# A change to a kernel

A Trainium2 kernel in Tile for eight cores. Each change is traced through the code before it is run; then its result is given, and at the end why.

## The inputs

From the reference program:

~~~python
D_MODEL = 1024
BATCH = 1
SEQ = 512
DEPTH = 1
D_MIX = D_MODEL
C_CONV = D_MIX // 4
C_POOL = D_MIX // 4
C_ATTN = D_MIX - C_CONV - C_POOL
DIFF_HEADS = 4
DIFF_HEAD_DIM = C_ATTN // (2 * DIFF_HEADS)
CONV_WIDTH = 31
POOL_WINDOWS = (2, 4, 8, 16)
POOL_GROUP = C_POOL // len(POOL_WINDOWS)
N_IN = 2 * C_CONV + C_POOL + 3 * C_ATTN
N_EXPERT_GROUPS = 4
EXPERTS_PER_GROUP = 4
N_EXPERTS = N_EXPERT_GROUPS * EXPERTS_PER_GROUP
D_EXPERT = D_MODEL // 4
MOE_TOP_K = 2
ATTN_BLOCK = 128
NORM_EPS = 1e-6
kernel_name = "hymba_conv_pool_diffattn_hmoe"
_drawn_inputs = setup_float32
def setup_float32(seed: int = 0) -> dict:
    key = jax.random.key(0)
    ks = iter(jax.random.split(key, 40))
    L = DEPTH
    def nrm(shape, scale):
        return jax.random.normal(next(ks), shape, jnp.float32) * scale
    def gain(shape):
        return 1.0 + nrm(shape, 0.02)
    return {
        "x": nrm((BATCH, SEQ, D_MODEL), 1.0),
        "attn_norm_g": gain((L, D_MODEL)),
        "w_in": nrm((L, D_MODEL, N_IN), D_MODEL ** -0.5),
        "conv_w": nrm((L, CONV_WIDTH, C_CONV), CONV_WIDTH ** -0.5),
        "conv_b": nrm((L, C_CONV), 0.02),
        "conv_ln_g": gain((L, C_CONV)),
        "conv_ln_b": nrm((L, C_CONV), 0.02),
        "conv_pw_w": nrm((L, C_CONV, C_CONV), C_CONV ** -0.5),
        "conv_pw_b": nrm((L, C_CONV), 0.02),
        "pool_w": nrm((L, len(POOL_WINDOWS), POOL_GROUP, POOL_GROUP), POOL_GROUP ** -0.5),
        "pool_scale": gain((L, C_POOL)),
        "q_norm_g": gain((L, DIFF_HEAD_DIM)),
        "k_norm_g": gain((L, DIFF_HEAD_DIM)),
        "lambda_q1": nrm((L, DIFF_HEAD_DIM), 0.1),
        "lambda_k1": nrm((L, DIFF_HEAD_DIM), 0.1),
        "lambda_q2": nrm((L, DIFF_HEAD_DIM), 0.1),
        "lambda_k2": nrm((L, DIFF_HEAD_DIM), 0.1),
        "attn_sub_norm_g": gain((L, 2 * DIFF_HEAD_DIM)),
        "w_out": nrm((L, D_MIX, D_MODEL), D_MIX ** -0.5),
        "ffn_norm_g": gain((L, D_MODEL)),
        "router_g_w": nrm((L, D_MODEL, N_EXPERT_GROUPS), D_MODEL ** -0.5),
        "router_g_b": nrm((L, N_EXPERT_GROUPS), 0.01),
        "router_e_w": nrm((L, D_MODEL, N_EXPERTS), D_MODEL ** -0.5),
        "router_e_b": nrm((L, N_EXPERTS), 0.01),
        "w_gate": nrm((L, N_EXPERTS, D_MODEL, D_EXPERT), D_MODEL ** -0.5),
        "w_up": nrm((L, N_EXPERTS, D_MODEL, D_EXPERT), D_MODEL ** -0.5),
        "w_down": nrm((L, N_EXPERTS, D_EXPERT, D_MODEL), D_EXPERT ** -0.5),
    }
def setup_float32(seed=0):
    import zlib
    import numpy as np
    out = dict(_drawn_inputs(seed))
    spreads = {}
    factors = {'conv_b': 4.198,
     'conv_ln_g': 26.146,
     'conv_ln_b': 25.375,
     'conv_pw_b': 18.929,
     'pool_scale': 21.121,
     'q_norm_g': 5.093,
     'k_norm_g': 4.612,
     'lambda_k1': 2.715,
     'attn_sub_norm_g': 17.171,
     'router_g_b': 64.0,
     'router_e_b': 54.403,
     'ffn_norm_g': 7.729}
    for name, (base, spread) in spreads.items():
        noise = np.random.default_rng([zlib.crc32(name.encode()), seed]).standard_normal(out[name].shape)
        drawn = base * np.exp(spread * noise) if base else spread * noise
        out[name] = __import__('jax').numpy.asarray(drawn.astype(out[name].dtype))
    for name, factor in factors.items():
        out[name] = (out[name] * factor).astype(out[name].dtype)
    return out
def setup_inputs():
    return {k: jnp.asarray(v).astype(jnp.bfloat16) for k, v in setup_float32(0).items()}
~~~

## The kernel

This version passes the check below. Parts that the changes do not touch are left out, as marked.

~~~python
import numpy as np
import ml_dtypes
import concourse.bass as bass
from concourse import mybir
BF = mybir.dt.bfloat16
F32 = mybir.dt.float32
FR = mybir.dt.float32r
AF = mybir.ActivationFunctionType
ALU = mybir.AluOpType
AX = mybir.AxisListType
ET = mybir.EngineType
EPS = 1e-6
NEG = -1.0e30
MESH = ("core_a", "core_b", "hbm")
def input_shard_spec():
    return {
        "w_gate": (None, MESH, None, None),
        "w_up": (None, MESH, None, None),
        "w_down": (None, MESH, None, None),
    }
def _core_constants():
    c = np.zeros((8, 128, 132), np.float32)
# ... lines 23 to 41 left out
def _sum_selectors():
    s = np.zeros((128, 8, 128), np.float32)
    for R in range(8):
        for i in range(16):
            for j in range(4):
                for h in range(2):
                    s[R * 16 + i, j * 2 + h, h * 64 + 16 * j + i] = 1.0
    return s.astype(ml_dtypes.bfloat16)
def kernel(tc, ins, outs):
# ... lines 51 to 56 left out
    GROUPS = [list(range(8))]
# ... lines 58 to 61 left out
    ):
        def psum(tag, bufs, dtype=F32, shape=None):
            return pp.tile(shape or [128, 512], dtype, name=tag, tag=tag, bufs=bufs)
        def split(name, shape, src, eng=None):
            hi = sb.tile(shape, BF, name=name + "_h")
            lo = sb.tile(shape, BF, name=name + "_l")
            nc.scalar.copy(hi[:], src)
            (eng or nc.vector).tensor_tensor(lo[:], src, hi[:], ALU.subtract)
            return hi, lo
        early = tc.sbuf_pool(name="ea", bufs=1)
        ea = early.__enter__()
        x_sb = [ea.tile([128, 1024], BF, name=f"x{i}") for i in range(4)]
        wqkv = ea.tile([128, 8, 256], BF, name="wqkv")
        wcp = sb.tile([128, 8, 768], BF, name="wcp")
        x_own = sb.tile([128, 1024], BF, name="x_own")
        ident = sb.tile([128, 128], BF, name="ident")
        identf = sb.tile([128, 128], F32, name="identf")
        cst = sb.tile([128, 132], F32, name="cst")
        va = sb.tile([128, 128], BF, name="va")
        vb = sb.tile([128, 128], BF, name="vb")
        vec = sb.tile([128, 128], BF, name="vec")
        sgate = sb.tile([16, 256], BF, name="sgate")
        sel = sb.tile([128, 8, 128], BF, name="sel")
        w_out = sb.tile([128, 8, 1024], BF, name="w_out")
        w_pw = sb.tile([128, 2, 256], BF, name="w_pw")
        w_pool = sb.tile([128, 2, 128], BF, name="w_pool")
        wr = sb.tile([128, 8, 20], BF, name="wr")
        rb = sb.tile([64, 20], BF, name="rb")
        wg = [sb.tile([128, 8, 256], BF, name=f"wg{e}") for e in range(2)]
        wu = [sb.tile([128, 8, 256], BF, name=f"wu{e}") for e in range(2)]
        e1_out = sb.tile([128, 8, 64], F32, name="e1_out")
        hfa = [sb.tile([128, 8, 4, 64], BF, name=f"hfa{i}") for i in range(2)]
        gat = sb.tile([16, 8, 64], BF, name="gat")
        rs = [sb.tile([128, 4, 256], BF, name=f"rs{c}") for c in range(4)]
        fin = [sb.tile([128, 8, 128], BF, name=f"fin{c}") for c in range(4)]
# ... lines 97 to 118 left out
        for n, nm in enumerate(("lambda_q1", "lambda_k1", "lambda_q2", "lambda_k2")):
# ... lines 120 to 125 left out
        for at, nm in ((78, "conv_b"), (80, "conv_ln_g"), (82, "conv_ln_b"), (84, "conv_pw_b"), (86, "pool_scale")):
# ... lines 127 to 143 left out
        tabs = ea.tile([128, 512], F32, name="tabs")
        epst = sb.tile([128, 1], F32, name="epst")
        ones_bf = sb.tile([128, 128], BF, name="ones_bf")
        ones_f = sb.tile([128, 128], F32, name="ones_f")
        eps64 = sb.tile([128, 2, 128], BF, name="eps64")
        epsf = sb.tile([128, 128], F32, name="epsf")
        blkr = sb.tile([128, 128], FR, name="blkr")
        identr = sb.tile([128, 128], FR, name="identr")
        blk = sb.tile([128, 128], F32, name="blk")
        shift = sb.tile([128, 128], BF, name="shift")
        xT = sb.tile([128, 8, 544], BF, name="xT")
        gA = sb.tile([128, 8], F32, name="gA")
        gB = sb.tile([128, 16], F32, name="gB")
        vecT = sb.tile([128, 128], F32, name="vecT")
        wh = ea.tile([128, 8, 256], BF, name="wh")
        wl = ea.tile([128, 8, 256], BF, name="wl")
        wf = ea.tile([128, 8, 128], F32, name="wf")
        st = sb.tile([128, 5, 4], F32, name="st")
        d1 = ea.tile([128, 544], F32, name="d1")
        dg = ea.tile([128, 512], BF, name="dg")
        eps2 = sb.tile([128, 1], F32, name="eps2")
        v_sb = ea.tile([128, 4, 128], FR, name="v_sb")
        qh = ea.tile([128, 512], BF, name="qh")
        ql = ea.tile([128, 512], BF, name="ql")
        kh = ea.tile([128, 2, 2, 256], BF, name="kh")
        o_sb = sb.tile([128, 512], F32, name="o_sb")
        hw = ea.tile([128, 8, 96], F32, name="hw")
        rown = sb.tile([128, 96], F32, name="rown")
        cw = sb.tile([128, 62], BF, name="cw")
        diag = [sb.tile([128, 31, 128], BF, name=f"diag{h}") for h in range(2)]
        p0 = ea.tile([128, 2, 96], F32, name="p0")
        sA = ea.tile([128, 2, 96], F32, name="sA")
        sB = ea.tile([128, 2, 96], F32, name="sB")
        sC = ea.tile([128, 2, 96], F32, name="sC")
        sD = ea.tile([128, 2, 96], F32, name="sD")
        dsum = sb.tile([128, 2, 64], F32, name="dsum")
        hTo = [sb.tile([128, 8, 96], BF, name=f"hTo{q}") for q in range(2)]
        cen = sb.tile([128, 256], F32, name="cen")
        yb, xc, ec, mixP, mixC = (sb.tile([128, 2, 64], F32, name=n) for n in ("yb", "xc", "ec", "mixP", "mixC"))
        xq = sb.tile([128, 2, 64], BF, name="xq")
        rl = sb.tile([128, 64], F32, name="rl")
        oa = sb.tile([128, 4, 64], F32, name="oa")
        oq = sb.tile([128, 4, 64], BF, name="oq")
        ol = sb.tile([128, 256], F32, name="ol")
        mixA = sb.tile([128, 4, 64], F32, name="mixA")
        mixA2 = [sb.tile([128, 4, 64], BF, name=f"mixA{q}") for q in range(2)]
        mixP2 = [sb.tile([128, 2, 64], BF, name=f"mixP{q}") for q in range(2)]
        mixC2 = [sb.tile([128, 2, 64], BF, name=f"mixC{q}") for q in range(2)]
        sc = [sb.tile([128, 2, 64], BF, name=f"sc{q}") for q in range(2)]
        dpl = [sb.tile([128, 2, 64], BF, name=f"dpl{q}") for q in range(2)]
        gpid = nc.gpsimd.partition_id()
        tpid = nc.tensor.partition_id()
        with tc.collective(
            replica_groups=GROUPS,
            shared_outs=[e1_out[:], hfa[0][:], hfa[1][:], gat[:]] + [r[:] for r in rs] + [f[:] for f in fin],
            sems=12,
        ) as cc:
            sm = cc.sems
            def send(at, dst, src, **pat):
                inc = cc.remote_dma_broadcast_einops(dst, src, remote_sem=sm[at], **pat)
                cc.wait_inc(sm[at], inc, acquire=[dst])
            qk = [None, None]
            zv = psum("acc", 1)
            oT = None
            def cols(t, n, w):
                return t.rearrange("p (k o) -> p k o", o=1).to_broadcast([128, n, w])
            trs = {}
            def xpose(i):
                trs[i] = psum("tr", 2, BF, [128, 8, 128])
                for k in range(8):
                    nc.tensor.transpose(trs[i][:, k, :], x_sb[i][:, 128 * k:128 * k + 128], ident[:])
            def xevac(i):
                nc.vector.tensor_copy(xT[:, :, 32 + 128 * i:160 + 128 * i], trs[i][:])
            gram = {}
            def fill(n):
                f = psum("ms", 2)
                for _ in range(n):
                    nc.tensor.matmul(f[:, 0:128], lhsT=warm[:, 0:128], rhs=warm[:, 0:128], start=True, stop=True)
            def rowsum_mm(i):
                if i == 0:
                    gram[0] = psum("mm", 3)
                xs = slice(32 + 128 * i, 160 + 128 * i)
                for k in range(8):
                    nc.tensor.matmul(gram[0][:, 128 * i:128 * i + 128], lhsT=xT[:, k, xs], rhs=xT[:, k, xs], start=(i == 0 and k == 0), stop=(k == 7), skip_group_check=True)
            def rowsum(i):
                nc.vector.tensor_tensor_reduce(dg[:, 128 * i:128 * i + 128], gram[0][:, 128 * i:128 * i + 128], ident[:], 1.0, 1024.0 * EPS, ALU.mult, ALU.add, st[:, 0, i:i + 1])
            def qkproj(h, ks=range(8)):
                if 0 in ks:
                    qk[h] = psum("mm", 3)
                for k in ks:
                    for q, w in enumerate((wh, wl)):
                        nc.tensor.matmul(qk[h][:, 0:256], lhsT=w[:, k, 0:128], rhs=xT[:, k, 32 + 256 * h:288 + 256 * h], start=(k == 0 and q == 0), stop=(k == 7 and q == 1))
            def vproj(q, i):
                for k in range(8):
                    nc.tensor.matmul(zv[:, 128 * i:128 * i + 128], lhsT=xT[:, k, 32 + 128 * i:160 + 128 * i], rhs=(wh, wl)[q][:, k, 128:256], start=(q == 0 and i == 0 and k == 0), stop=(q == 1 and k == 7), skip_group_check=True)
            def vout(i):
                nc.vector.tensor_scalar(v_sb[:, i, :], zv[:, 128 * i:128 * i + 128], st[:, 2, i:i + 1], None, op0=ALU.mult)
            nrm = {}
            def qknorm_a(h):
                sq = wk.tile([128, 256], FR, name="sq")
                nc.scalar.activation(sq[:], qk[h][:, 0:256], AF.Square)
                ssm = psum("ms", 2)
                nc.tensor.matmul(ssm[:, 0:256], lhsT=blkr[:], rhs=sq[:], start=True, stop=False)
                for q in range(2):
                    nc.tensor.matmul(ssm[:, 0:256], lhsT=eps64[:, q, :], rhs=dg[:, 256 * h:256 * h + 256], start=False, stop=(q == 1))
                rr = wk.tile([128, 256], F32, name="rr")
                nc.scalar.activation(rr[:], ssm[:, 0:256], AF.Ln, bias=eps2[:], scale=1.0 / 64)
                nc.scalar.activation(rr[:], rr[:], AF.Exp, scale=-0.5)
                nrm[h] = rr
            def qknorm_b(h):
                hs = slice(256 * h, 256 * h + 256)
                qn = wk.tile([128, 256], F32, name="qn")
                nc.vector.scalar_tensor_tensor(qn[:], qk[h][:, 0:256], gB[:, 8:9], nrm[h][:], ALU.mult, ALU.mult)
                nc.scalar.copy(qh[:, hs], qn[:])
                nc.vector.tensor_tensor(ql[:, hs], qn[:], qh[:, hs], ALU.subtract)
            def qknorm_c(h):
                hs = slice(256 * h, 256 * h + 256)
                ksp = psum("ms", 2)
                nc.tensor.matmul(ksp[:, 0:256], lhsT=shift[:], rhs=qh[:, hs], start=True, stop=True)
                nc.tensor.matmul(ksp[:, 256:512], lhsT=shift[:], rhs=ql[:, hs], start=True, stop=True, skip_group_check=True)
                nc.scalar.copy(kh[:, :, h, :], ksp[:].rearrange("p (q t) -> p q t", q=2))
            def vrstd():
                nc.scalar.activation(st[:, 2, :], st[:, 0, :], AF.Ln, scale=1.0 / 1024)
                nc.scalar.activation(st[:, 2, :], st[:, 2, :], AF.Exp, scale=-0.5)
            def diag_rows():
                for i in range(4):
                    nc.gpsimd.tensor_scalar(d1[:, 32 + 128 * i:160 + 128 * i], identf[:], st[:, 0, i:i + 1], None, op0=ALU.mult)
            att = {}
            def att_s(i):
                n = 128 * (i + 1)
                S = psum("mm", 3)
                khf = kh[:].rearrange("p q h t -> p q (h t)")
                qs = slice(128 * i, 128 * i + 128)
                nc.tensor.matmul(S[:, 0:n], lhsT=qh[:, qs], rhs=khf[:, 0, 0:n], start=True, stop=False)
                nc.tensor.matmul(S[:, 0:n], lhsT=qh[:, qs], rhs=khf[:, 1, 0:n], start=False, stop=False)
                nc.tensor.matmul(S[:, 0:n], lhsT=ql[:, qs], rhs=khf[:, 0, 0:n], start=False, stop=True)
                ss = wk.tile([128, 512], F32, name="ss")
                mx = wk.tile([128, 4], F32, name="mx", bufs=4)
                nc.vector.tensor_tensor_reduce(ss[:, 0:n], S[:, 0:n], tabs[:, 512 - n:512], 1.0, 3.0e38, ALU.add, ALU.min, mx[:, 0:1])
                P = wk.tile([128, 512], FR, name="P")
                nc.scalar.activation(P[:, 0:n], ss[:, 0:n], AF.Exp, bias=mx[:, 0:1], scale=-1.0, accum_out=mx[:, 1:2])
                att[i] = (P, mx)
            def att_t(i):
                P, mx = att[i]
                tp = psum("tr", 2, F32, [128, 4, 128])
                for b in range(i + 1):
                    nc.tensor.matmul(tp[:, b, :], lhsT=P[:, 128 * b:128 * b + 128], rhs=identr[:], start=True, stop=True, skip_group_check=True)
                pT = wk.tile([128, 4, 128], FR, name="pT")
                nc.vector.reciprocal(mx[:, 2:3], mx[:, 1:2])
                D = wk.tile([128, 128], F32, name="D")
                nc.vector.tensor_scalar(D[:], identf[:], mx[:, 2:3], coef[:], op0=ALU.mult, op1=ALU.mult)
                if i < 2:
                    nc.vector.tensor_copy(pT[:, 0:i + 1, :], tp[:, 0:i + 1, :])
                elif i == 2:
                    nc.scalar.copy(pT[:, 0:3, :], tp[:, 0:3, :])
                else:
                    nc.scalar.copy(pT[:, 0:2, :], tp[:, 0:2, :])
                    nc.vector.tensor_copy(pT[:, 2:4, :], tp[:, 2:4, :])
                att[i] = (pT, D)
            def att_o(i):
                pT, D = att[i]
                qs = slice(128 * i, 128 * i + 128)
                bcp = psum("ms", 2)
                nc.tensor.matmul(bcp[:, 0:128], lhsT=ones_f[:], rhs=D[:], start=True, stop=True)
                bcs = wk.tile([128, 128], F32, name="bcs")
                nc.scalar.copy(bcs[:], bcp[:, 0:128])
                for b in range(i + 1):
                    nc.tensor.matmul(oT[:, qs], lhsT=v_sb[:, b, :], rhs=pT[:, b, :], start=(b == 0), stop=(b == i), skip_group_check=True)
                nc.vector.tensor_tensor(o_sb[:, qs], oT[:, qs], bcs[:], ALU.mult)
            lp = sb.tile([128, 2], F32, name="lp")
            le = sb.tile([128, 2], F32, name="le")
            coef = sb.tile([128, 1], F32, name="coef")
            subg = sb.tile([128, 1], F32, name="subg")
            warm = sb.tile([128, 512], BF, name="warm")
            uc = {}
            def conv_h():
                nc.gpsimd.tensor_tensor(hw[:], xT[:, :, bass.ds(gpid * 64, 96)], cols(gA[:], 8, 96), ALU.mult)
                nc.gpsimd.tensor_copy(hTo[0][:], hw[:])
                nc.gpsimd.tensor_tensor(hTo[1][:], hw[:], hTo[0][:], ALU.subtract)
            def conv_vec():
                vpt = psum("ms", 2, BF, [128, 1024])
                nc.tensor.transpose(vpt[:, 0:128], vec[:], ident[:])
                nc.vector.tensor_copy(vecT[:], vpt[:, 0:128])
                nc.vector.tensor_copy(cw[:], vecT[:, 16:78])
            def conv_diag(h, js):
                n = len(js)
                src = cw[:].rearrange("p (j h) -> p j h", h=2)[:, js[0]:js[0] + n, h:h + 1].to_broadcast([128, n, 128])
                nc.gpsimd.affine_select(out=diag[h][:, js[0]:js[0] + n, :], in_=src, pattern=[[0, n], [-1, 128]], compare_op=ALU.is_equal, fill=0.0, base=0, channel_multiplier=1)
            def conv_rstd():
                msx = psum("ms", 2)
                nc.tensor.matmul(msx[:, 0:96], lhsT=ones_f[:], rhs=d1[:, bass.ds(tpid * 64, 96)], start=True, stop=True)
                nc.scalar.activation(rown[:], msx[:, 0:96], AF.Ln, scale=1.0 / 1024)
                nc.scalar.activation(rown[:], rown[:], AF.Exp, scale=-0.5)
            def conv_ag(t):
                if t == 0:
                    uc["ag"] = psum("mm", 3)
                for k in range(8):
                    for q in range(2):
                        nc.tensor.matmul(uc["ag"][:, 96 * t:96 * t + 96], lhsT=wcp[:, k, 128 * t:128 * t + 128], rhs=hTo[q][:, k, :], start=(t == 0 and k == 0 and q == 0), stop=(k == 7 and q == 1), skip_group_check=True)
            def conv_pp(t):
                if t == 0:
                    uc["pp"] = psum("mm", 3)
                for k in range(8):
                    for q in range(2):
                        nc.tensor.matmul(uc["pp"][:, 96 * t:96 * t + 96], lhsT=wcp[:, k, 512 + 128 * t:640 + 128 * t], rhs=hTo[q][:, k, :], start=(t == 0 and k == 0 and q == 0), stop=(k == 7 and q == 1), skip_group_check=True)
            def rb3(n):
                return rown[:].rearrange("p (o t) -> p o t", o=1).to_broadcast([128, n, 96])
            agn = ea.tile([128, 4, 96], F32, name="agn")
            eg = ea.tile([128, 2, 96], F32, name="eg")
            uf = ea.tile([128, 2, 96], F32, name="uf")
            u = [sb.tile([128, 2, 96], BF, name=f"u{q}") for q in range(2)]
            def conv_sig():
                nc.vector.tensor_tensor(agn[:], uc["ag"][:, 0:384].rearrange("p (a t) -> p a t", a=4), rb3(4), ALU.mult)
                nc.vector.tensor_scalar(eg[:], agn[:, 2:4, :], -43.0, None, op0=ALU.max)
                nc.scalar.activation(eg[:], eg[:], AF.Exp, scale=-1.0)
                nc.scalar.activation(eg[:], eg[:], AF.Ln, bias=1.0)
                nc.scalar.activation(eg[:], eg[:], AF.Exp, scale=-1.0)
            def conv_u():
                nc.vector.tensor_tensor(uf[:], agn[:, 0:2, :], eg[:], ALU.mult)
                nc.scalar.copy(u[0][:], uf[:])
                nc.vector.tensor_tensor(u[1][:], uf[:], u[0][:], ALU.subtract)
            def conv_taps(t, js=range(31)):
                if t == 0:
                    uc["cp"] = psum("mm", 3)
                for j in js:
                    for q in range(2):
                        nc.tensor.matmul(uc["cp"][:, 64 * t:64 * t + 64], lhsT=diag[t][:, j, :], rhs=u[q][:, t, 2 + j:66 + j], start=(t == 0 and j == 0 and q == 0), stop=(j == 30 and q == 1), skip_group_check=True)
            with tc.manual_schedule(engines={ET.PE, ET.Activation, ET.DVE, ET.Pool}):
# ... lines 372 to 380 left out
                nc.vector.tensor_copy(eps64[:, 0, :], epsf[:])
                nc.vector.tensor_tensor(eps64[:, 1, :], epsf[:], eps64[:, 0, :], ALU.subtract)
                nc.vector.memset(cen[:, 128:256], -1.0 / 256)
                nc.vector.memset(blk[:], 0.0)
# ... lines 385 to 387 left out
                nc.vector.memset(xT[:, :, 0:32], 0.0)
# ... lines 389 to 397 left out
                def wsplit(k):
                    nc.scalar.activation(wh[:, k, 0:128], wqkv[:, k, 0:128], AF.Copy, scale=gA[:, k:k + 1])
                    nc.vector.scalar_tensor_tensor(wl[:, k, 0:128], wqkv[:, k, 0:128], gA[:, k:k + 1], wh[:, k, 0:128], ALU.mult, ALU.subtract)
# ... lines 401 to 413 left out
                nc.gpsimd.tensor_copy(wh[:, :, 128:256], wf[:])
                nc.gpsimd.tensor_tensor(wl[:, :, 128:256], wf[:], wh[:, :, 128:256], ALU.subtract)
                conv_h()
                qkproj(0)
                rowsum(0)
                rowsum(1)
                qkproj(1, range(4))
                vpb = psum("ms", 2, BF, [128, 1024])
                nc.tensor.transpose(vpb[:, 0:128], vb[:], ident[:])
                nc.vector.tensor_copy(gB[:], vpb[:, 0:16])
                qknorm_a(0)
                rowsum_mm(2)
                rowsum_mm(3)
                qkproj(1, range(4, 8))
                rowsum(2)
                rowsum(3)
                nc.vector.tensor_copy(identf[:], ident[:])
                nc.vector.tensor_scalar(shift[:, 0:64], identf[:, 64:128], -0.125, None, op0=ALU.mult)
                qknorm_b(0)
                nc.vector.tensor_tensor(lp[:, 0:1], gB[:, 9:10], gB[:, 10:11], ALU.mult)
                nc.vector.tensor_tensor(lp[:, 1:2], gB[:, 11:12], gB[:, 12:13], ALU.mult)
                nc.vector.tensor_copy(identr[:], ident[:])
                vproj(0, 0)
                qknorm_a(1)
                vproj(0, 1)
                qknorm_c(0)
                nc.vector.tensor_scalar(tabs[:], tabs[:], cst[:, 0:1], None, op0=ALU.mult)
                diag_rows()
                vproj(0, 2)
                vproj(0, 3)
                lps = psum("ms", 2)
                nc.tensor.matmul(lps[:, 0:2], lhsT=ones_f[:], rhs=lp[:], start=True, stop=True)
                nc.scalar.activation(le[:], lps[:, 0:2], AF.Exp)
                qknorm_b(1)
                att_s(0)
                att_s(1)
                nc.vector.scalar_tensor_tensor(coef[:], le[:, 0:1], 0.2, le[:, 1:2], ALU.add, ALU.subtract)
                nc.vector.scalar_tensor_tensor(coef[:], coef[:], cst[:, 2:3], cst[:, 1:2], ALU.mult, ALU.add)
                conv_vec()
                vproj(1, 0)
                qknorm_c(1)
                for h, js in ((0, range(0, 16)), (0, range(16, 31)), (1, range(0, 16)), (1, range(16, 31))):
                    conv_diag(h, js)
                vrstd()
                vproj(1, 1)
                vproj(1, 2)
                att_t(0)
                att_s(2)
                vproj(1, 3)
                vout(0)
                vout(1)
                att_t(1)
                att_s(3)
                vout(2)
                vout(3)
                conv_rstd()
                oT = psum("acc", 1)
                att_o(0)
                conv_ag(0)
                att_o(1)
                att_t(2)
                conv_ag(1)
                att_t(3)
                att_o(2)
                conv_ag(2)
                att_o(3)
                send(0, e1_out[:], o_sb[:].rearrange("p (s t) -> p s t", s=8), rearrange="R p S t -> S p R t")
                conv_ag(3)
                conv_sig()
                nc.vector.tensor_scalar(cen[:, 0:128], identf[:], 1.0, -1.0 / 256, op0=ALU.mult, op1=ALU.add)
                nc.vector.tensor_scalar(subg[:], gB[:, 13:14], 0.8, None, op0=ALU.mult)
                conv_pp(0)
                conv_pp(1)
                conv_u()
# ... lines 488 to 503 left out
                conv_taps(1, range(16))
                def mix_out(m, hl, at, last=False):
                    for k in range(8):
                        for q in range(2):
                            nc.tensor.matmul(x1v[:, k, :], lhsT=w_out[:, m, 128 * k:128 * k + 128], rhs=hl[q][:, at, :], start=False, stop=(last and q == 1), skip_group_check=True)
# ... lines 509 to 528 left out
                nc.scalar.copy(mixA2[0][:], mixA[:])
# ... lines 530 to 541 left out
                nc.scalar.copy(dpl[0][:], dsum[:])
                nc.vector.tensor_tensor(dpl[1][:], dsum[:], dpl[0][:], ALU.subtract)
                ypp = psum("ms", 2)
                for t in range(2):
                    for q in range(2):
                        nc.tensor.matmul(ypp[:, 64 * t:64 * t + 64], lhsT=w_pool[:, t, :], rhs=dpl[q][:, t, :], start=(t == 0 and q == 0), stop=(q == 1), skip_group_check=True)
# ... lines 548 to 552 left out
                nc.vector.tensor_tensor(mixP[:], ypp[:, 0:128].rearrange("p (a b) -> p a b", a=2), cols(vecT[:, 86:88], 2, 64), ALU.mult)
# ... lines 554 to 558 left out
                nc.scalar.copy(mixP2[0][:], mixP[:])
                nc.vector.tensor_tensor(mixP2[1][:], mixP[:], mixP2[0][:], ALU.subtract)
# ... lines 561 to 570 left out
            wd = [la.tile([128, 2, 1024], BF, name=f"wd{e}") for e in range(2)]
            for e in range(2):
                nc.sync.dma_start(out=wd[e][:], in_=ins["w_down"][0, e].rearrange("(k p) n -> p k n", p=128))
            xsq = la.tile([128, 8, 64], BF, name="xsq")
            nc.scalar.activation(xsq[:], x1v, AF.Square)
            x1g = la.tile([128, 8, 64], F32, name="x1g")
# ... lines 577 to 580 left out
            nl = sb.tile([128, 64], F32, name="nl")
            nc.scalar.activation(nl[:], nps[:, 0:64], AF.Ln, bias=epst[:], scale=1.0 / 1024)
            nc.scalar.activation(nl[:], nl[:], AF.Exp, scale=-0.5)
            hf = [sb.tile([128, 4, 64], BF, name=f"hf{i}") for i in range(2)]
            hfl = [sb.tile([128, 4, 64], BF, name=f"hfl{i}") for i in range(2)]
            hff = [sb.tile([128, 4, 64], F32, name=f"hff{i}") for i in range(2)]
            for i in range(2):
                nc.vector.tensor_tensor(hff[i][:], x1g[:, 4 * i:4 * i + 4, :], nl[:].rearrange("p (o t) -> p o t", o=1).to_broadcast([128, 4, 64]), ALU.mult)
                nc.vector.tensor_copy(hf[i][:], hff[i][:])
                send(1 + i, hfa[i][:], hf[i][:], repeat="R p k t -> S p R k t")
                nc.vector.tensor_tensor(hfl[i][:], hff[i][:], hf[i][:], ALU.subtract)
            xh = la.tile([128, 8, 192], BF, name="xh")
            xl = la.tile([128, 8, 192], BF, name="xl")
# ... lines 594 to 601 left out
            lo = sb.tile([64, 20], F32, name="lo")
            nc.vector.tensor_tensor(lo[:], lg[0:64, 0:20], rb[:], ALU.add)
            r8 = sb.tile([64, 16], F32, name="r8")
            nc.vector.reduce_max(r8[:, 0:1], lo[:, 0:4], axis=AX.X)
            nc.vector.tensor_scalar(r8[:, 1:2], r8[:, 0:1], -1.0, None, op0=ALU.mult)
            gex = sb.tile([64, 4], F32, name="gex")
            nc.scalar.activation(gex[:], lo[:, 0:4], AF.Exp, bias=r8[:, 1:2], accum_out=r8[:, 2:3])
            pen = sb.tile([64, 4], F32, name="pen")
            nc.vector.tensor_scalar(pen[:], lo[:, 0:4], r8[:, 0:1], NEG, op0=ALU.is_lt, op1=ALU.mult)
            lm = sb.tile([64, 4, 4], F32, name="lm")
            nc.vector.tensor_tensor(lm[:], lo[:, 4:20].rearrange("p (g e) -> p g e", g=4), pen[:].rearrange("p (g o) -> p g o", o=1).to_broadcast([64, 4, 4]), ALU.add)
            lm2 = lm[:].rearrange("p g e -> p (g e)")
            m8 = sb.tile([64, 8], F32, name="m8")
            nc.vector.max(m8[:], lm2)
            nc.vector.tensor_scalar(r8[:, 3:4], m8[:, 0:1], -1.0, None, op0=ALU.mult)
            ee = sb.tile([64, 16], F32, name="ee")
            nc.scalar.activation(ee[:], lm2, AF.Exp, bias=r8[:, 3:4])
            gu = sb.tile([64, 16], F32, name="gu")
# ... lines 620 to 622 left out
            gates = sb.tile([64, 16], BF, name="gates")
# ... lines 624 to 626 left out
            with tc.manual_schedule(engines={ET.PE}):
                for e in range(2):
                    for ft in range(2):
                        gp = psum("mm", 3)
                        up = psum("mm", 3)
                        for kk in range(2):
# ... lines 633 to 635 left out
                            if e == 0 and ft == 0 and kk == 0:
                                gtp = psum("tr", 2, BF, [128, 8, 128])
                                nc.tensor.transpose(gtp[0:16, 0, 0:64], gates[:], ident[0:64, 0:64])
                                gT = sb.tile([16, 64], BF, name="gT")
                                nc.vector.tensor_copy(gT[:], gtp[0:16, 0, 0:64])
                                send(3, gat[:], gT[:], repeat="R e t -> S e R t")
                        if e == 0 and ft == 0:
                            for q in range(2):
                                gb = psum("ms", 2)
                                nc.tensor.matmul(gb[:], lhsT=sgate[:, 128 * q:128 * q + 128], rhs=gat[:].rearrange("e r t -> e (r t)"), start=True, stop=True)
                                gs = la.tile([128, 512], BF, name=f"gbc{q}")
                                nc.scalar.copy(gs[:], gb[:])
                                gbc.append(gs)
                        sg = la.tile([128, 512], BF, name="sg", tag="sg", bufs=2)
                        nc.scalar.activation(sg[:], gp[:], AF.Silu)
                        ug = la.tile([128, 512], BF, name="ug", tag="ug", bufs=2)
                        nc.vector.tensor_tensor(ug[:], up[:], gbc[e][:], ALU.mult)
                        a = la.tile([128, 4, 128], BF, name=f"act{e}{ft}")
# ... lines 654 to 657 left out
            for c in range(4):
                ysb = la.tile([128, 4, 256], BF, name="ysb", tag="ysb", bufs=2)
# ... lines 660 to 669 left out
                fp = psum("ms", 2)
                first = True
                for h in range(2):
                    lo_c = 64 if h == 0 else 0
                    for part in (xh, xl):
                        nc.tensor.matmul(fp[:, 0:128], lhsT=part[:, 2 * c + h, lo_c:lo_c + 128], rhs=ident[:], start=first, stop=False)
                        first = False
                for j in range(4):
                    for h in range(2):
                        nc.tensor.matmul(fp[:, 0:128], lhsT=sel[:, 2 * j + h, :], rhs=rs[c][:, j, 128 * h:128 * h + 128], start=False, stop=(j == 3 and h == 1))
                fo = wk.tile([128, 128], BF, name="fo")
# ... lines 681 to 685 left out
            late.__exit__(None, None, None)
~~~

## The check

Each version is built for the chip and then run in the instruction-level simulator with its race detector on. The run must end, and the outputs must be finite and agree with the reference within bounds. A version can fail by a data race, a semaphore race, a deadlock, NaN or inf, wrong values, a read of memory that it has not written, or a refusal by the build. The simulator fills memory that was never written with NaN and refuses most reads of bytes that still belong to an earlier tile. Tile gives a tile its slot at its first write; tiles of one tag take their slots in the order in which the code first writes them, while other ready work may be reordered; a deadlock over slots is found when the kernel is built.

## Change 1, to the kernel above

~~~diff
--- before.py
+++ after.py
@@ -148,6 +148,7 @@
         eps64 = sb.tile([128, 2, 128], BF, name="eps64")
         epsf = sb.tile([128, 128], F32, name="epsf")
         blkr = sb.tile([128, 128], FR, name="blkr")
+        ones_r = sb.tile([128, 128], FR, name="ones_r")
         identr = sb.tile([128, 128], FR, name="identr")
         blk = sb.tile([128, 128], F32, name="blk")
         shift = sb.tile([128, 128], BF, name="shift")
@@ -178,8 +179,10 @@
         sD = ea.tile([128, 2, 96], F32, name="sD")
         dsum = sb.tile([128, 2, 64], F32, name="dsum")
         hTo = [sb.tile([128, 8, 96], BF, name=f"hTo{q}") for q in range(2)]
-        cen = sb.tile([128, 256], F32, name="cen")
-        yb, xc, ec, mixP, mixC = (sb.tile([128, 2, 64], F32, name=n) for n in ("yb", "xc", "ec", "mixP", "mixC"))
+        cen = sb.tile([128, 256], FR, name="cen")
+        cenf = sb.tile([128, 256], F32, name="cenf")
+        yb = sb.tile([128, 2, 64], FR, name="yb")
+        xc, ec, mixP, mixC = (sb.tile([128, 2, 64], F32, name=n) for n in ("xc", "ec", "mixP", "mixC"))
         xq = sb.tile([128, 2, 64], BF, name="xq")
         rl = sb.tile([128, 64], F32, name="rl")
         oa = sb.tile([128, 4, 64], F32, name="oa")
@@ -191,7 +194,7 @@
         mixC2 = [sb.tile([128, 2, 64], BF, name=f"mixC{q}") for q in range(2)]
         sc = [sb.tile([128, 2, 64], BF, name=f"sc{q}") for q in range(2)]
         dpl = [sb.tile([128, 2, 64], BF, name=f"dpl{q}") for q in range(2)]
-        gpid = nc.gpsimd.partition_id()
+        vpid = nc.vector.partition_id()
         tpid = nc.tensor.partition_id()
         with tc.collective(
             replica_groups=GROUPS,
@@ -290,7 +293,7 @@
                     nc.tensor.matmul(tp[:, b, :], lhsT=P[:, 128 * b:128 * b + 128], rhs=identr[:], start=True, stop=True, skip_group_check=True)
                 pT = wk.tile([128, 4, 128], FR, name="pT")
                 nc.vector.reciprocal(mx[:, 2:3], mx[:, 1:2])
-                D = wk.tile([128, 128], F32, name="D")
+                D = wk.tile([128, 128], FR, name="D")
                 nc.vector.tensor_scalar(D[:], identf[:], mx[:, 2:3], coef[:], op0=ALU.mult, op1=ALU.mult)
                 if i < 2:
                     nc.vector.tensor_copy(pT[:, 0:i + 1, :], tp[:, 0:i + 1, :])
@@ -304,7 +307,7 @@
                 pT, D = att[i]
                 qs = slice(128 * i, 128 * i + 128)
                 bcp = psum("ms", 2)
-                nc.tensor.matmul(bcp[:, 0:128], lhsT=ones_f[:], rhs=D[:], start=True, stop=True)
+                nc.tensor.matmul(bcp[:, 0:128], lhsT=ones_r[:], rhs=D[:], start=True, stop=True)
                 bcs = wk.tile([128, 128], F32, name="bcs")
                 nc.scalar.copy(bcs[:], bcp[:, 0:128])
                 for b in range(i + 1):
@@ -317,9 +320,9 @@
             warm = sb.tile([128, 512], BF, name="warm")
             uc = {}
             def conv_h():
-                nc.gpsimd.tensor_tensor(hw[:], xT[:, :, bass.ds(gpid * 64, 96)], cols(gA[:], 8, 96), ALU.mult)
-                nc.gpsimd.tensor_copy(hTo[0][:], hw[:])
-                nc.gpsimd.tensor_tensor(hTo[1][:], hw[:], hTo[0][:], ALU.subtract)
+                nc.vector.tensor_tensor(hw[:], xT[:, :, bass.ds(vpid * 64, 96)], cols(gA[:], 8, 96), ALU.mult)
+                nc.scalar.copy(hTo[0][:], hw[:])
+                nc.vector.tensor_tensor(hTo[1][:], hw[:], hTo[0][:], ALU.subtract)
             def conv_vec():
                 vpt = psum("ms", 2, BF, [128, 1024])
                 nc.tensor.transpose(vpt[:, 0:128], vec[:], ident[:])
@@ -335,11 +338,13 @@
                 nc.scalar.activation(rown[:], msx[:, 0:96], AF.Ln, scale=1.0 / 1024)
                 nc.scalar.activation(rown[:], rown[:], AF.Exp, scale=-0.5)
             def conv_ag(t):
-                if t == 0:
-                    uc["ag"] = psum("mm", 3)
+                nm = "ag" if t > 1 else "av"
+                if t % 2 == 0:
+                    uc[nm] = psum("mm", 3)
+                o = 96 * t
                 for k in range(8):
                     for q in range(2):
-                        nc.tensor.matmul(uc["ag"][:, 96 * t:96 * t + 96], lhsT=wcp[:, k, 128 * t:128 * t + 128], rhs=hTo[q][:, k, :], start=(t == 0 and k == 0 and q == 0), stop=(k == 7 and q == 1), skip_group_check=True)
+                        nc.tensor.matmul(uc[nm][:, o:o + 96], lhsT=wcp[:, k, 128 * t:128 * t + 128], rhs=hTo[q][:, k, :], start=(t % 2 == 0 and k == 0 and q == 0), stop=(k == 7 and q == 1), skip_group_check=True)
             def conv_pp(t):
                 if t == 0:
                     uc["pp"] = psum("mm", 3)
@@ -348,18 +353,20 @@
                         nc.tensor.matmul(uc["pp"][:, 96 * t:96 * t + 96], lhsT=wcp[:, k, 512 + 128 * t:640 + 128 * t], rhs=hTo[q][:, k, :], start=(t == 0 and k == 0 and q == 0), stop=(k == 7 and q == 1), skip_group_check=True)
             def rb3(n):
                 return rown[:].rearrange("p (o t) -> p o t", o=1).to_broadcast([128, n, 96])
-            agn = ea.tile([128, 4, 96], F32, name="agn")
+            agn = ea.tile([128, 2, 96], F32, name="agn")
             eg = ea.tile([128, 2, 96], F32, name="eg")
             uf = ea.tile([128, 2, 96], F32, name="uf")
             u = [sb.tile([128, 2, 96], BF, name=f"u{q}") for q in range(2)]
             def conv_sig():
-                nc.vector.tensor_tensor(agn[:], uc["ag"][:, 0:384].rearrange("p (a t) -> p a t", a=4), rb3(4), ALU.mult)
-                nc.vector.tensor_scalar(eg[:], agn[:, 2:4, :], -43.0, None, op0=ALU.max)
+                gv = uc["ag"][:, 192:384].rearrange("p (a t) -> p a t", a=2)
+                nc.vector.tensor_tensor(agn[:], gv, rb3(2), ALU.mult)
+                nc.vector.tensor_scalar(eg[:], agn[:], -43.0, None, op0=ALU.max)
                 nc.scalar.activation(eg[:], eg[:], AF.Exp, scale=-1.0)
                 nc.scalar.activation(eg[:], eg[:], AF.Ln, bias=1.0)
                 nc.scalar.activation(eg[:], eg[:], AF.Exp, scale=-1.0)
+                nc.vector.tensor_tensor(eg[:], eg[:], rb3(2), ALU.mult)
             def conv_u():
-                nc.vector.tensor_tensor(uf[:], agn[:, 0:2, :], eg[:], ALU.mult)
+                nc.vector.tensor_tensor(uf[:], uc["av"][:, 0:192].rearrange("p (a t) -> p a t", a=2), eg[:], ALU.mult)
                 nc.scalar.copy(u[0][:], uf[:])
                 nc.vector.tensor_tensor(u[1][:], uf[:], u[0][:], ALU.subtract)
             def conv_taps(t, js=range(31)):
@@ -380,11 +387,12 @@
                 nc.vector.memset(epsf[:], EPS / 16)
                 nc.vector.tensor_copy(eps64[:, 0, :], epsf[:])
                 nc.vector.tensor_tensor(eps64[:, 1, :], epsf[:], eps64[:, 0, :], ALU.subtract)
-                nc.vector.memset(cen[:, 128:256], -1.0 / 256)
+                nc.vector.memset(cenf[:, 128:256], -1.0 / 256)
                 nc.vector.memset(blk[:], 0.0)
                 nc.vector.memset(blk[0:64, 0:64], 1.0)
                 nc.vector.memset(blk[64:128, 64:128], 1.0)
                 nc.vector.tensor_copy(blkr[:], blk[:])
+                nc.vector.tensor_copy(ones_r[:], ones_f[:])
                 nc.vector.memset(xT[:, :, 0:32], 0.0)
                 nc.vector.memset(d1[:, 0:32], 1.0 / 128)
                 nc.vector.memset(shift[:], 0.0)
@@ -413,78 +421,79 @@
                 nc.gpsimd.tensor_tensor(wf[:], wqkv[:, :, 128:256], cols(gA[:], 8, 128), ALU.mult)
                 nc.gpsimd.tensor_copy(wh[:, :, 128:256], wf[:])
                 nc.gpsimd.tensor_tensor(wl[:, :, 128:256], wf[:], wh[:, :, 128:256], ALU.subtract)
-                conv_h()
+                rowsum_mm(2)
                 qkproj(0)
                 rowsum(0)
                 rowsum(1)
-                qkproj(1, range(4))
                 vpb = psum("ms", 2, BF, [128, 1024])
                 nc.tensor.transpose(vpb[:, 0:128], vb[:], ident[:])
                 nc.vector.tensor_copy(gB[:], vpb[:, 0:16])
+                qkproj(1, range(4))
+                rowsum_mm(3)
                 qknorm_a(0)
-                rowsum_mm(2)
-                rowsum_mm(3)
+                conv_h()
                 qkproj(1, range(4, 8))
+                qknorm_b(0)
                 rowsum(2)
                 rowsum(3)
+                vproj(0, 0)
                 nc.vector.tensor_copy(identf[:], ident[:])
                 nc.vector.tensor_scalar(shift[:, 0:64], identf[:, 64:128], -0.125, None, op0=ALU.mult)
-                qknorm_b(0)
                 nc.vector.tensor_tensor(lp[:, 0:1], gB[:, 9:10], gB[:, 10:11], ALU.mult)
                 nc.vector.tensor_tensor(lp[:, 1:2], gB[:, 11:12], gB[:, 12:13], ALU.mult)
-                nc.vector.tensor_copy(identr[:], ident[:])
-                vproj(0, 0)
                 qknorm_a(1)
-                vproj(0, 1)
                 qknorm_c(0)
                 nc.vector.tensor_scalar(tabs[:], tabs[:], cst[:, 0:1], None, op0=ALU.mult)
+                vproj(0, 1)
+                qknorm_b(1)
                 diag_rows()
                 vproj(0, 2)
+                att_s(0)
+                att_s(1)
                 vproj(0, 3)
+                qknorm_c(1)
                 lps = psum("ms", 2)
                 nc.tensor.matmul(lps[:, 0:2], lhsT=ones_f[:], rhs=lp[:], start=True, stop=True)
                 nc.scalar.activation(le[:], lps[:, 0:2], AF.Exp)
-                qknorm_b(1)
-                att_s(0)
-                att_s(1)
+                nc.vector.tensor_copy(identr[:], ident[:])
+                conv_vec()
+                vproj(1, 0)
+                att_s(2)
                 nc.vector.scalar_tensor_tensor(coef[:], le[:, 0:1], 0.2, le[:, 1:2], ALU.add, ALU.subtract)
                 nc.vector.scalar_tensor_tensor(coef[:], coef[:], cst[:, 2:3], cst[:, 1:2], ALU.mult, ALU.add)
-                conv_vec()
-                vproj(1, 0)
-                qknorm_c(1)
                 for h, js in ((0, range(0, 16)), (0, range(16, 31)), (1, range(0, 16)), (1, range(16, 31))):
                     conv_diag(h, js)
+                vproj(1, 1)
+                att_t(0)
+                att_s(3)
                 vrstd()
-                vproj(1, 1)
                 vproj(1, 2)
-                att_t(0)
-                att_s(2)
                 vproj(1, 3)
+                att_t(1)
                 vout(0)
                 vout(1)
-                att_t(1)
-                att_s(3)
                 vout(2)
                 vout(3)
-                conv_rstd()
                 oT = psum("acc", 1)
                 att_o(0)
-                conv_ag(0)
                 att_o(1)
                 att_t(2)
-                conv_ag(1)
+                conv_rstd()
+                conv_ag(2)
                 att_t(3)
                 att_o(2)
-                conv_ag(2)
+                conv_ag(3)
                 att_o(3)
                 send(0, e1_out[:], o_sb[:].rearrange("p (s t) -> p s t", s=8), rearrange="R p S t -> S p R t")
-                conv_ag(3)
                 conv_sig()
-                nc.vector.tensor_scalar(cen[:, 0:128], identf[:], 1.0, -1.0 / 256, op0=ALU.mult, op1=ALU.add)
-                nc.vector.tensor_scalar(subg[:], gB[:, 13:14], 0.8, None, op0=ALU.mult)
+                conv_ag(0)
+                conv_ag(1)
+                conv_u()
                 conv_pp(0)
                 conv_pp(1)
-                conv_u()
+                nc.vector.tensor_scalar(cenf[:, 0:128], identf[:], 1.0, -1.0 / 256, op0=ALU.mult, op1=ALU.add)
+                nc.vector.tensor_copy(cen[:], cenf[:])
+                nc.vector.tensor_scalar(subg[:], gB[:, 13:14], 0.8, None, op0=ALU.mult)
                 conv_taps(0)
                 nc.vector.tensor_tensor(p0[:], uc["pp"][:, 0:192].rearrange("p (a t) -> p a t", a=2), rb3(2), ALU.mult)
                 nc.gpsimd.tensor_tensor(sA[:, :, 8:96], p0[:, :, 8:96], p0[:, :, 7:95], ALU.add)
@@ -526,6 +535,12 @@
                 vp = psum("mm", 3)
                 for t in range(2):
                     nc.tensor.matmul(vp[:, 0:64], lhsT=ones_bf[:], rhs=xq[:, t, :], start=(t == 0), stop=(t == 1))
+                nc.scalar.copy(dpl[0][:], dsum[:])
+                nc.vector.tensor_tensor(dpl[1][:], dsum[:], dpl[0][:], ALU.subtract)
+                ypp = psum("ms", 2)
+                for t in range(2):
+                    for q in range(2):
+                        nc.tensor.matmul(ypp[:, 64 * t:64 * t + 64], lhsT=w_pool[:, t, :], rhs=dpl[q][:, t, :], start=(t == 0 and q == 0), stop=(q == 1), skip_group_check=True)
                 nc.scalar.copy(mixA2[0][:], mixA[:])
                 nc.vector.tensor_tensor(mixA2[1][:], mixA[:], mixA2[0][:], ALU.subtract)
                 nc.scalar.activation(rl[:], vp[:, 0:64], AF.Ln, bias=epst[:], scale=1.0 / 256)
@@ -539,25 +554,19 @@
                 nc.scalar.activation(ec[:], ec[:], AF.Exp, scale=-1.0)
                 nc.scalar.activation(ec[:], ec[:], AF.Ln, bias=1.0)
                 nc.scalar.activation(ec[:], ec[:], AF.Exp, scale=-1.0)
-                nc.scalar.copy(dpl[0][:], dsum[:])
-                nc.vector.tensor_tensor(dpl[1][:], dsum[:], dpl[0][:], ALU.subtract)
-                ypp = psum("ms", 2)
-                for t in range(2):
-                    for q in range(2):
-                        nc.tensor.matmul(ypp[:, 64 * t:64 * t + 64], lhsT=w_pool[:, t, :], rhs=dpl[q][:, t, :], start=(t == 0 and q == 0), stop=(q == 1), skip_group_check=True)
+                nc.vector.tensor_tensor(mixP[:], ypp[:, 0:128].rearrange("p (a b) -> p a b", a=2), cols(vecT[:, 86:88], 2, 64), ALU.mult)
+                nc.scalar.copy(mixP2[0][:], mixP[:])
+                nc.vector.tensor_tensor(mixP2[1][:], mixP[:], mixP2[0][:], ALU.subtract)
                 mix_out(6, mixA2, 2)
                 mix_out(7, mixA2, 3)
                 nc.vector.tensor_tensor(xc[:], xc[:], ec[:], ALU.mult)
                 nc.scalar.copy(sc[0][:], xc[:])
                 nc.vector.tensor_tensor(sc[1][:], xc[:], sc[0][:], ALU.subtract)
-                nc.vector.tensor_tensor(mixP[:], ypp[:, 0:128].rearrange("p (a b) -> p a b", a=2), cols(vecT[:, 86:88], 2, 64), ALU.mult)
                 pwp = psum("ms", 2)
                 for t in range(2):
                     for k in range(2):
                         for q in range(2):
                             nc.tensor.matmul(pwp[:, 64 * t:64 * t + 64], lhsT=w_pw[:, k, 128 * t:128 * t + 128], rhs=sc[q][:, k, :], start=(t == 0 and k == 0 and q == 0), stop=(k == 1 and q == 1), skip_group_check=True)
-                nc.scalar.copy(mixP2[0][:], mixP[:])
-                nc.vector.tensor_tensor(mixP2[1][:], mixP[:], mixP2[0][:], ALU.subtract)
                 nc.vector.tensor_tensor(mixC[:], pwp[:, 0:128].rearrange("p (a b) -> p a b", a=2), cols(vecT[:, 84:86], 2, 64), ALU.add)
                 nc.scalar.copy(mixC2[0][:], mixC[:])
                 nc.vector.tensor_tensor(mixC2[1][:], mixC[:], mixC2[0][:], ALU.subtract)
@@ -584,10 +593,12 @@
             hf = [sb.tile([128, 4, 64], BF, name=f"hf{i}") for i in range(2)]
             hfl = [sb.tile([128, 4, 64], BF, name=f"hfl{i}") for i in range(2)]
             hff = [sb.tile([128, 4, 64], F32, name=f"hff{i}") for i in range(2)]
+            nlb = nl[:].rearrange("p (o t) -> p o t", o=1).to_broadcast([128, 4, 64])
             for i in range(2):
-                nc.vector.tensor_tensor(hff[i][:], x1g[:, 4 * i:4 * i + 4, :], nl[:].rearrange("p (o t) -> p o t", o=1).to_broadcast([128, 4, 64]), ALU.mult)
-                nc.vector.tensor_copy(hf[i][:], hff[i][:])
+                nc.vector.tensor_tensor(hf[i][:], x1g[:, 4 * i:4 * i + 4, :], nlb, ALU.mult)
                 send(1 + i, hfa[i][:], hf[i][:], repeat="R p k t -> S p R k t")
+            for i in range(2):
+                nc.gpsimd.tensor_tensor(hff[i][:], x1g[:, 4 * i:4 * i + 4, :], nlb, ALU.mult)
                 nc.vector.tensor_tensor(hfl[i][:], hff[i][:], hf[i][:], ALU.subtract)
             xh = la.tile([128, 8, 192], BF, name="xh")
             xl = la.tile([128, 8, 192], BF, name="xl")
@@ -655,7 +666,7 @@
                             a[:].rearrange("p j (r i) -> p r j i", i=16), ug[:].rearrange("p (r j i) -> p r j i", j=4, i=16),
                             sg[:].rearrange("p (r j i) -> p r j i", j=4, i=16), ALU.mult)
                         act.append(a)
-            for c in range(4):
+            def down(c):
                 ysb = la.tile([128, 4, 256], BF, name="ysb", tag="ysb", bufs=2)
                 for jj in range(2):
                     yp = psum("mm", 3)
@@ -667,13 +678,17 @@
                     else:
                         nc.vector.tensor_copy(ysb[:, 2:4, :], yp[:].rearrange("p (a b) -> p a b", a=2))
                 send(4 + c, rs[c][:], ysb[:], rearrange="R (S i) j d -> S (R i) j d")
-                fp = psum("ms", 2)
+            fps = {}
+            def resid(c):
+                fps[c] = psum("ms", 2)
                 first = True
                 for h in range(2):
                     lo_c = 64 if h == 0 else 0
                     for part in (xh, xl):
-                        nc.tensor.matmul(fp[:, 0:128], lhsT=part[:, 2 * c + h, lo_c:lo_c + 128], rhs=ident[:], start=first, stop=False)
+                        nc.tensor.matmul(fps[c][:, 0:128], lhsT=part[:, 2 * c + h, lo_c:lo_c + 128], rhs=ident[:], start=first, stop=False)
                         first = False
+            def collect(c):
+                fp = fps[c]
                 for j in range(4):
                     for h in range(2):
                         nc.tensor.matmul(fp[:, 0:128], lhsT=sel[:, 2 * j + h, :], rhs=rs[c][:, j, 128 * h:128 * h + 128], start=False, stop=(j == 3 and h == 1))
@@ -683,4 +698,17 @@
                 for h in range(2):
                     dst = out[0, :, 256 * c + 128 * h:256 * c + 128 * h + 128].rearrange("(r t) d -> t r d", t=64)
                     nc.sync.dma_start(out=dst, in_=fin[c][64 * h:64 * h + 64, :, :])
+            with tc.manual_schedule(engines={ET.PE, ET.Pool, ET.DVE, ET.Activation}):
+                down(0)
+                down(1)
+                resid(0)
+                collect(0)
+                down(2)
+                resid(1)
+                collect(1)
+                down(3)
+                resid(2)
+                collect(2)
+                resid(3)
+                collect(3)
             late.__exit__(None, None, None)
~~~

### Trace

1. Hunks in the diff's order.
- New `ones_r` (FR, `sb`, 512 B per partition).
- `cen` and `yb` become FR; new `cenf` (F32, 1024 B).
- `gpid` goes; `vpid` is a register on Vector.
- `D` becomes FR and `att_o` multiplies by `ones_r`.
- `conv_h` moves from Pool to Vector and Scalar.
- `conv_ag` fills two `mm` tiles, `"av"` and `"ag"`; `agn` halves; `conv_sig` and `conv_u` follow.
- The memset goes to `cenf`; `ones_r` is copied from `ones_f`.
- The manual order of projections, attention and conv changes (tags `mm`, `ms`, `tr`, `acc`, and the `wk` tiles).
- `dpl`, `ypp`, `mixP` and `mixP2` move earlier.
- `hf` is written directly; `hff` goes to Pool.
- The tail splits into `down`, `resid`, `collect` under a four-engine manual schedule.

2. New names. `nc.vector.tensor_copy(ones_r[:], ones_f[:])` follows the `blkr` copy. The `ones_f` writer is in a left-out line, so its place relative to the copy is not visible. `cenf[:, 128:256]` is set early and `cenf[:, 0:128]` just before `tensor_copy(cen[:], cenf[:])`; both halves exist before the copy, which precedes `conv_taps(0)`. The matmuls on `cen` and `yb` are left out; both names changed type together, so that pair stays uniform. The cen values 255/256 and -1/256 are short binary fractions. `D` and `ones_r` are both FR, as are the passing pairs `P`/`identr` and `v_sb`/`pT`.

3. `conv_h`: can Vector read `xT[:, :, bass.ds(vpid * 64, 96)]`? The last core reads columns 448 to 543 of 544, in bounds. Both inputs are in SBUF from partition 0, so the different-quadrant hang in the Trainium skill's "VectorE: DVE Perf Modes" does not arise. All x blocks must be evacuated before it: the old `conv_h()`, directly after `wl[:, :, 128:256]`, already read that range, so the evacuations precede that point. The same fact covers `rowsum_mm(2)`, now in that place. A left-out use of `gpid` cannot be excluded or assumed.

4. `gram[0]`. Only `i == 0 and k == 0` starts, so `rowsum_mm(2)` and `(3)` find clear bits in their columns and overwrite, then accumulate. `rowsum(0)` and `(1)` read the bank between those two groups; Tile orders same-bank accesses of two engines. `rowsum(2)`, `(3)` follow `rowsum_mm(3)`. `qknorm_a(1)` reads `dg[:, 256:512]` after those. `qknorm_a(0)` reads `dg[:, 0:256]` after `rowsum(1)`. Ordered.

5. Read-before-write in the new order. `gB` is copied before `qknorm_b(0)`. `identf` and `shift` come before `qknorm_c(0)` and `diag_rows`. `tabs` is scaled before `att_s(0)`. `att_s(1)` has n=256, so `khf[:, 0, 0:256]` is h=0 only, written by `qknorm_c(0)`. `att_s(2)` has n=384 and follows `qknorm_c(1)`. `identr` and `coef` precede `att_t(0)`; `vrstd` precedes `vout(0)`; `conv_rstd` follows `diag_rows` and precedes `conv_sig`. Each is closed by its emitted position.

6. `mm`, three slots: gram, qk0, qk1, S0, S1, S2, S3, ag, av, pp, cp. qk0 ends at `qknorm_b(0)`, gram at `rowsum(3)`, qk1 at `qknorm_b(1)`, all on Vector before `att_s(0)`. Each S ends at its `tensor_tensor_reduce`. ag ends at the `agn` multiply, av at `conv_u`, which now precedes `conv_pp(0)`. At most two of ag, av, pp are live when cp comes. No cycle.

7. `wk` slots. The new order has `att_s(2)` before `att_t(0)`, so P0, P1, P2 are wanted together. The pool's count is left out; could this deadlock? The old order bounds it. With one slot, `pT` of `att_t(1)` on Vector would wait for `att_o(0)`, whose `oT` waits for `vout(3)`, later on Vector: a cycle. The old kernel builds, so at least two slots.
With two, the P2 Exp on Scalar waits for the P0 matmuls of `att_t(0)` on TensorE. Those sit behind `ksp`, `lps`, `vpt`, S2 and `vproj(1, 1)`. `kh` and `le` come from Scalar instructions ahead of the P2 Exp; S2 takes a free `mm` slot. So TensorE reaches `att_t(0)` without P2.
The P3 Exp likewise waits for `att_t(1)` on TensorE, behind S3, `vproj(1, 2)` and `vproj(1, 3)`; none needs P3. `vrstd` waits behind P3 on Scalar, and only `vout`, after `att_t(1)`, needs it. A wait pointing forward in the code, but no cycle. `pT2` waits for `att_o(0)`, emitted earlier. `mx` has four.

8. `ms`, two slots: vpb, ssm0, ssm1, ksp0, ksp1, lps, vpt, bcp0, bcp1, msx, bcp2, bcp3. Every evacuation is emitted with its tile. `acc`: `oT` follows `vout(3)`. `tr`: tp2 follows the copies of tp0 and tp1. Closed.

9. `conv_ag`. Calls run t=2, 3, 0, 1. t=2 creates `ag`, starts at columns 192:288; t=3 writes 288:384 without a start, over clear bits. t=0 creates `av` at 0:96, t=1 writes 96:192. The Trainium skill's "PSUM — Partial Sum Buffer" states this idiom: one `first_mm` per bank, later disjoint columns overwrite. `conv_sig` reads 192:384, exactly t=2 and 3; `conv_u` reads 0:192. Arithmetic: `eg` = sigmoid(g·r)·r, times raw a, equals (a·r)·sigmoid(g·r). One PSUM input each. Correct.

10. Pool branch. `dpl[0]` now copies `dsum` right after `vp`. The `dsum` writers are in left-out lines; the printed chain begins with `p0` and `sA` well above, but its end is unseen. `ypp` holds one `ms` slot until the moved `mixP`, before `pwp`. `mixP2` still precedes its use.

11. `hf`. Vector writes BF directly; `hff` is computed on Pool from `x1g` and `nl`, both SBUF, so no PSUM reaches Pool. `hfl` = `hff` - `hf`, so high plus low still restores the product. `send` reads `hf`, never rewritten.

12. Tail. Order: down 0, 1, resid 0, collect 0, down 2, resid 1, collect 1, down 3, resid 2, collect 2, resid 3, collect 3. `fps[0]` ends in collect 0; at most one or two `ms` tiles are live. `ysb` of c=2 needs only send 4 finished. Collect 0 waits for `rs[0]`, which every core sends in down 0 before any collect, so no cross-core cycle. The start is in `resid`, the stop in `collect`, with no other writer of that bank between. Every `rs[c]` keeps its own semaphore.

13. Weighing. Space grows by 1536 B in `sb` against 768 B saved in `ea`; the total cannot be formed. No fault follows from printed lines. The riskiest new access is P2's first write ahead of P0's release, closed by `att_t(0)` on TensorE needing only P0 and `identr`. Remaining doubt lies in left-out writers (`ones_f`, `dsum`, `yb`). Forecast: the version passes.

Verdict before the run: it passes the check (chance of passing: 77 in 100).

### Result

The version passed the check.

## Why change 1 passed

A near version deadlocked:

~~~text
concourse.bass_interp.DeadlockException: Deadlock detected!
Tile acc_624 (needed by I-629, InstMatmult from kernel.py::314) is waiting for a slot of tag 'acc' (without tag= or offset=, a tile's tag is its name) of pool 'ps' (bufs=1); all of that tag's slots are held by acc_268.
If the tiles on a line above must be live at the same time, raise bufs= for their tag or give some of them another tag.
Core 0, ins I-630, InstTensorTensor from kernel.py::315 deadlocked waiting for instruction I-629, InstMatmult from kernel.py::314 to complete in instruction I-630
[cut]
~~~

From that version to this one:

~~~diff
--- before.py
+++ after.py
@@ -473,9 +473,9 @@
                 vout(0)
                 vout(1)
+                vout(2)
+                vout(3)
                 oT = psum("acc", 1)
                 att_o(0)
                 att_o(1)
-                vout(2)
-                vout(3)
                 att_t(2)
                 conv_rstd()
~~~

The `acc` tag is where the near version broke. `zv = psum("acc", 1)` and `oT = psum("acc", 1)` share one slot, so the first write of `oT` in `att_o(0)` waits until the last reader of `zv` is done. That reader is `vout(3)` on Vector. Here `vout(2)` and `vout(3)` are written before `oT = psum("acc", 1)`, and Vector is in the manual schedule, so both come before the `o_sb` multiply of `att_o(0)`.

The near version put them after `att_o(1)`. Its message says `acc_624`, needed by matmul I-629, waits for the slot held by `acc_268`, and TensorTensor I-630 waits for I-629. Counted from the hunk header `@@ -304,7 +307,7 @@`, line 314 is the matmul into `oT` and line 315 the `o_sb` multiply, and the near version differs only from line 473 on; so `acc_624` is `oT`, its first writer is in `att_o(0)`, and the holder `acc_268` is `zv`. I-630 stands on Vector ahead of `vout(2)` and `vout(3)`, which alone could free `zv`: a cycle. The printed message is cut before any line on `vout`; that link comes from the code.

The deciding rule, from the message and the check's slot rule, is that a one-slot tag's holder must be released before the next tile's first write. The kernel before the change also had both calls before `oT`.

On a chip. No chip run of this version is shown, and a pass in the simulator leaves that open.

The trace in hindsight. The forecast was right. Step 8 decided it with "`oT` follows `vout(3)`", and step 7 had already spelled out a cycle with the same link, for a one-slot `wk` pool: `oT` waits for a `vout(3)` that stands later on Vector. Step 13 ranked the P2 write as riskiest instead; the near run deadlocked on the `acc` order instead. The pass settles the doubts about the left-out writers of `ones_f`, `dsum` and `yb`, and that space suffices. Step 2 on `cen`, step 10 and the slot count in step 7 rested on left-out lines or inference.

To carry over. When a reorder moves evacuations of a PSUM tile whose tag has one slot, check that every reader of the old tile precedes, on its in-order engine, any instruction that depends on the next tile's first write.
